# A change to a kernel

A Trainium2 kernel in raw Bass. Each change is traced through the code before it is run; then its result is given, and at the end why.

## The inputs

From the reference program:

~~~python
D_MODEL = 1024
BATCH = 1
SEQ = 128
DEPTH = 1
DEC_BATCH = 1
DEC_SEQ = 1024
PAST_LEN = 256
GRID_W = 64
MIX_WIDTH = D_MODEL
POOL_WIDTH = MIX_WIDTH // 4
POOL_WINDOWS = (2, 4, 8, 16)
N_POOL_GROUPS = len(POOL_WINDOWS)
POOL_GROUP = POOL_WIDTH // N_POOL_GROUPS
NA_WIDTH = MIX_WIDTH // 2
NA_HEAD_DIM = 64
NA_HEADS = NA_WIDTH // NA_HEAD_DIM
NA_ROWS = 8
NA_COLS = 16
Q_BLOCK = 128
DN_WIDTH = MIX_WIDTH - POOL_WIDTH - NA_WIDTH
DN_HEAD_DIM = 64
DN_HEADS = DN_WIDTH // DN_HEAD_DIM
DN_CONV = 4
DN_CHUNK = 64
N_EXPERTS = 16
N_EXPERT_GROUPS = 4
EXPERTS_PER_GROUP = N_EXPERTS // N_EXPERT_GROUPS
TOP_K = 2
D_EXPERT = 512
IN_SIZES = (POOL_WIDTH, NA_WIDTH, NA_WIDTH, NA_WIDTH, 3 * DN_WIDTH, DN_WIDTH, 2 * DN_HEADS, 2 * DN_HEADS)
IN_WIDTH = sum(IN_SIZES)
EPS = 1e-6
F32 = jnp.float32
kernel_name = 'hybrid_pool_natten_deltanet_moe_diffusion_step'
~~~

The reference program's inputs, by name, type and shape:

~~~text
x_prompt: float32 [1, 128, 1024]
x_sample: float32 [1, 1024, 1024]
cache_na_k: float32 [1, 1, 8, 256, 64]
cache_na_v: float32 [1, 1, 8, 256, 64]
state_dn: float32 [1, 1, 2, 4, 64, 64]
c: float32 [1, 1024]
c_ctx: float32 [1024]
norm1_g: float32 [1, 1024]
norm2_g: float32 [1, 1024]
w_ada: float32 [1, 1024, 6144]
b_ada: float32 [1, 6144]
w_in: float32 [1, 1024, 2832]
w_out: float32 [1, 1024, 1024]
w_pool: float32 [1, 4, 64, 64]
pool_scale: float32 [1, 256]
q_norm_g: float32 [1, 64]
k_norm_g: float32 [1, 64]
rpb: float32 [1, 8, 15, 31]
dn_conv_w: float32 [1, 4, 768]
dn_a_log: float32 [1, 2, 4]
dn_dt_bias: float32 [1, 2, 4]
dn_norm_g: float32 [1, 64]
w_router: float32 [1024, 16]
b_router: float32 [16]
w_gate: float32 [1, 16, 1024, 512]
w_up: float32 [1, 16, 1024, 512]
w_down: float32 [1, 16, 512, 1024]
~~~

## The kernel

This version passes the check below. Parts that the changes do not touch are left out, as marked.

~~~python
import concourse.bass as bass
from concourse import mybir
F32 = mybir.dt.float32
U32 = mybir.dt.uint32
F32R = mybir.dt.float32r
ALU = mybir.AluOpType
ACT = mybir.ActivationFunctionType
AX = mybir.AxisListType
P = 128
D = 1024
KD = D // P
CTX, LAT = 128, 1024
N_TOK = CTX + LAT
NT = N_TOK // P
POOL_W, NA_W, DN_W = 256, 512, 256
HEAD = 64
NA_H, DN_H = NA_W // HEAD, DN_W // HEAD
IN_W = POOL_W + 3 * NA_W + 3 * DN_W + DN_W + 4 * DN_H
PAST = 256
N_EXP, GRP, TOP = 16, 4, 2
# ... lines 21 to 34 left out
CAP = 256
UNITS = 6
UNIT_X, UNIT_H = 7, 6
OVER = (2 * N_TOK - 2 * CAP) // P
SLOTS = N_EXP * CAP + OVER * P
# ... lines 40 to 45 left out
ADA_EARLY = 2 * D // 512
ADA_ALL = 6 * D // 512
CST = {}
# ... lines 49 to 55 stand in the diff
THIRD = N_TOK // 3
def tile_of_third(v, t):
    return v[t // 3][:, :, (t % 3) * P:(t % 3 + 1) * P]
GROUPS = [(COL_Z, DN_W + 4 * DN_H, "zba", 0, 37880, 40056),
# ... lines 60 to 72 left out
    col, width = GROUPS[g][:2]
# ... lines 74 to 77 left out
def views(nc, s):
# ... lines 79 to 81 left out
    def view(at, *shape):
        n = 1
        for x in shape:
            n *= x
        assert at + n <= s.WORDS, (at, n)
        v = arena[:, at:at + n]
        if len(shape) == 2:
            v = v.rearrange("p (a b) -> p a b", a=shape[0])
        elif len(shape) == 3:
            v = v.rearrange("p (a b c) -> p a b c", a=shape[0], b=shape[1])
        return v
# ... lines 93 to 98 left out
    s.view = view
    s.cst = view(0, CST_W)
    cst = lambda name, *shape: view(CST[name][0], *(shape or (CST[name][1],)))
    s.ident, s.tri_f, s.tri_b, s.block = cst("ident"), cst("tri_f"), cst("tri_b"), cst("block")
    s.ident64, s.tri64 = cst("ident64"), cst("tri64", 3, HEAD)
# ... lines 104 to 110 stand in the diff
    s.gain1 = view(at, KD); at += 8
# ... lines 112 to 118 left out
    s.silu = view(at, KD, 2); at += 16
# ... lines 120 to 124 left out
    s.b_ada = view(30820, 2 * D)
# ... lines 126 to 135 left out
    for g, (_, width, _, _, x_at, high_at) in enumerate(GROUPS):
        s.w_whole.append(parts(f"w_whole{g}", x_at, KD, width, dtype=F32))
        s.w_low.append(parts(f"w_low{g}", x_at, KD, width))
        s.w_high.append(parts(f"w_high{g}", high_at, KD, width))
# ... lines 140 to 146 stand in the diff
    s.vc_tm = view(48116, 2, NA_W)
# ... lines 148 to 154 left out
    s.mod_late = [view(34400 + 512 * i, 512) for i in range(2)]
# ... lines 156 to 163 left out
    at = 26248
# ... lines 165 to 173 left out
        b.Y, b.kg, b.X, b.Z = b.diff, b.dec, view(at + 2560, 512), view(at + 3072, 512)
# ... lines 175 to 178 left out
    at = 37876
# ... lines 180 to 186 left out
    s.state = [view(at + 256 * i, 256) for i in range(4)]
# ... lines 188 to 199 left out
    s.x1 = view(42784, NT, D)
# ... lines 201 to 206 left out
    s.h2_ring = [view(40676 + D * i, D) for i in range(2)]
    s.g2_ring = [view(17408 + 4096 * i, KD, 512) for i in range(2)]
# ... lines 209 to 216 stand in the diff
    s.route = {}
    for name in ("score", "sel", "rank", "tmp", "mask", "weight", "off", "slot"):
# ... lines 219 to 221 left out
    for name in ("wsum", "hi", "lo"):
        s.route[name] = view(at, NT); at += NT
# ... lines 224 to 237 stand in the diff
    s.hid = [view(35840 + 1024 * i, 4, CAP) for i in range(2)]
    s.sg = [view(37888 + 256 * i, CAP) for i in range(2)]
    s.y_ring = [view(38400 + 1024 * i, D) for i in range(3)]
# ... lines 241 to 248 left out
    s.hid_whole = [view(38400 + 256 * i, CAP) for i in range(2)]
# ... lines 250 to 258 stand in the diff
    loaded, exp_done = sem("small_loaded"), sem("cond_exp_done")
    ada_in = [sem(f"ada_in{i}") for i in range(ADA_EARLY)]
    silu_done, rows_done, copied = sem("silu_done"), sem("mod_rows_done"), sem("mod_rows_copied")
    squared = sem("n1_squared")
    stored, turned, chain = sem("mod_rows_stored"), sem("mod_turned"), sem("mod_chain")
# ... lines 264 to 290 left out
        def _(act):
            act.wait_ge(loaded, 16 * 11)
            act.wait_ge(eps_set, 1)
            nc.scalar.activation(s.silu, s.cond, ACT.Silu).then_inc(silu_done, 1)
            for t in range(NT):
                act.wait_ge(s.x_in[t], 16)
                nc.scalar.activation(s.junk, s.x_all[:, t, :], ACT.Square, accum_out=s.ss[:, t:t + 1]).then_inc(squared, 1)
                act.wait_ge(squared, t + 1)
            nc.scalar.activation(s.rstd, s.ss, ACT.Sqrt, bias=s.epsc, scale=1.0 / D)
# ... lines 300 to 334 left out
    sem = s.sem
    rstd_done, high_done = sem("n1_rstd_done"), sem("n1_high")
    xn_ready, turned, act_out, dve_out = sem("xn_ready"), sem("xn_turned"), sem("n1_act_out"), sem("n1_dve_out")
# ... lines 338 to 341 left out
        def _(sp):
            load_projection(sp, s, d, 0)
        @block.scalar
        def _(act):
            for t in range(NT):
                act.wait_ge(turned, t + 1)
                c = 0 if t == 0 else 1
                for k in range(KD // 2):
                    ps = place(t)[k // 4][:, (k % 4) * P:(k % 4 + 1) * P]
                    nc.scalar.activation(tile_of_third(s.hT_whole, t)[:, k], ps, ACT.Identity, bias=s.mod_b1[:, k, c:c + 1],
                                         scale=s.mod_a1[:, k, c:c + 1]).then_inc(act_out, 1)
                act.wait_ge(act_out, 4 * (t + 1))
                act.wait_ge(dve_out, 4 * (t + 1))
                nc.scalar.copy(tile_of_third(s.hT_high, t), tile_of_third(s.hT_whole, t)).then_inc(high_done, 1)
        @block.gpsimd
        def _(pool):
            for t in range(NT):
                pool.wait_ge(high_done, t + 1)
                nc.gpsimd.tensor_tensor(tile_of_third(s.hT_low, t), tile_of_third(s.hT_whole, t),
                                        tile_of_third(s.hT_high, t).bitcast(F32), ALU.subtract)
# ... lines 362 to 382 left out
        def _(pe):
            for t in range(NT):
                pe.wait_ge(xn_ready, t + 1)
                if t >= 2:
                    pe.wait_ge(act_out, 4 * (t - 1))
                    pe.wait_ge(dve_out, 4 * (t - 1))
                for k in range(KD):
                    tr = nc.tensor.transpose(place(t)[k // 4][:, (k % 4) * P:(k % 4 + 1) * P],
                                             s.xn_ring[t % 3][:, k * P:(k + 1) * P], s.ident)
                tr.then_inc(turned, 1)
def stage_project(nc, s, d):
    sem = s.sem
    product, act_out, dve_out, padded, v_stored = sem("proj_product"), sem("proj_act_out"), sem("proj_dve_out"), sem("proj_padded"), s.out_sem["v_stored"]
# ... lines 396 to 400 left out
    for g, (_, width, kind, first, _, _) in enumerate(GROUPS):
# ... lines 402 to 413 left out
    LAST_DN, LAST_V = last_of[3], last_of[9]
# ... lines 415 to 419 left out
        first = LAST_DN + 3 - LAST_DN % 2
# ... lines 421 to 423 left out
        g, wc, (t0, n), _ = units[i]
# ... lines 425 to 441 left out
        def _(pool):
            for at, n in ((0, 1), (CONV_CTX + CTX, 3), (CONV_LAT + LAT, 2)):
                nc.gpsimd.memset(s.qkv_fm[:, :, at:at + n], 0.0).then_inc(padded, 1)
            pool.wait_ge(product, LAST_V + 1)
            for at, n in ((0, POOL_PAD), (POOL_CTX + CTX, POOL_PAD), (POOL_LAT + LAT, POOL_PAD)):
                nc.gpsimd.memset(s.pool_fm[:, :, at:at + n], 0.0)
# ... lines 448 to 516 left out
    sem = s.sem
    cache_in, gain_in = sem("cache_in"), sem("kgain_row_in")
    squared, summed, std_done, r_done = sem("qk_squared"), sem("qk_summed"), sem("qk_std_done"), sem("qk_r_done")
    scaled, turned, out = sem("qk_scaled"), sem("qk_turned"), sem("qk_out")
    kc_turned, kc_out, kn_done, kn_stored = sem("kc_turned"), sem("kc_out"), sem("kn_done"), s.out_sem["kn_stored"]
# ... lines 522 to 525 left out
        def _(sp):
            for i in range(2):
                rows = slice(i * P, (i + 1) * P)
                sp.dma_start(s.kc_tm[:, i, :].rearrange("p (h d) -> p h d", h=NA_H),
                             d["cache_na_k"][0, 0, :, rows, :].rearrange("h p d -> p h d")).then_inc(cache_in, 16)
                sp.dma_start(s.vc_tm[:, i, :].rearrange("p (h d) -> p h d", h=NA_H),
                             d["cache_na_v"][0, 0, :, rows, :].rearrange("h p d -> p h d")).then_inc(cache_in, 16)
            sp.dma_start(s.kgain_row, d["k_norm_g"].to_broadcast([P, HEAD])).then_inc(gain_in, 16)
            sp.wait_ge(kn_done, 1)
            sp.dma_start(d["out_k"][0, 0].rearrange("h p d -> p h d"),
                         s.kn_ctx.rearrange("p (h d) -> p h d", h=NA_H)).then_inc(kn_stored, 16)
            sp.wait_ge(kn_stored, 16)
# ... lines 538 to 585 left out
def query_tiles():
    out = []
    rows, kh = LAT // GRID, 8
    for i in range(rows // 2):
        first = [min(max(r - kh // 2, 0), rows - kh) for r in (2 * i, 2 * i + 1)]
# ... lines 591 to 594 left out
def stage_attention(nc, s, d):
    sem = s.sem
# ... lines 597 to 603 stand in the diff
    J, Q = len(pairs), len(tiles)
# ... lines 605 to 613 left out
        t, r0, n, _ = tiles[q]
# ... lines 615 to 625 left out
        at = 2 * (j % 4) + par
        return v[:, at:at + 1]
    with nc.Block() as block:
        @block.sync
        def _(sp):
            load_late(sp, s, d, 0)
            for h in range(NA_H):
                if h >= 4:
                    sp.wait_ge(neg_max, 2 * Q * (h // 2 - 1))
                    sp.wait_ge(bias_ready, h - 3)
                for a in range(2):
                    src = bass.AP(tensor=d["rpb_rows"].tensor, offset=(h * 15 + 1 - a) * RPB_ROW + 15,
                                  ap=[[RPB_W - 1, GRID], [RPB_ROW, 14], [1, GRID]])
# ... lines 639 to 645 stand in the diff
                nc.gpsimd.tensor_tensor(b, s.colmask.unsqueeze(1).to_broadcast([P, 14, GRID]), b, ALU.subtract).then_inc(chain, 1)
# ... lines 647 to 651 left out
                pool.wait_ge(chain, 3 * h + 3)
# ... lines 653 to 666 stand in the diff
                n = min(len(blocks(pairs[j][1])), 4) * P
                act.wait_ge(turned, 2 * j + 2 - par)
                nc.scalar.copy(s.wT[par][:, 0:n], flipped(par)[:, 0:n]).then_inc(act_out, 1)
# ... lines 670 to 815 left out
    sem = s.sem
# ... lines 817 to 825 left out
    half = (slice(0, HEAD), slice(HEAD, P))
# ... lines 827 to 851 left out
            def link(ins):
                done[0] += 1
                ins.then_inc(chain, 1)
                dve.wait_ge(chain, done[0])
# ... lines 856 to 998 left out
    sem = s.sem
    both = lambda name: [sem(f"{name}_{x}") for x in "ab"]
    state_in, state_out, start, counts_in, pool_chain = sem("state_in"), s.out_sem["state_out"], sem("dn_start"), sem("counts_in"), sem("windows_chain")
    spread, gram, l_turned, x_turned, y_half, y_made, z_half, z_made, w_made = [both(n) for n in (
        "spread", "gram", "l_turned", "x_turned", "y_half", "y_made", "z_half", "z_made", "w_made")]
    diff, capped, l_ready, att_ready, m_ready, z_ready, y_ready = [both(n) for n in (
        "diff", "capped", "l_ready", "att_ready", "m_ready", "z_ready", "y_ready")]
# ... lines 1006 to 1010 left out
    half = (slice(0, HEAD), slice(HEAD, P))
# ... lines 1012 to 1030 left out
        return bass.AP(tensor=v.tensor, offset=v.offset + 8 * t[0] + 4 * order(n)[0],
                       ap=[list(v.ap[0]), [8 * (t[1] - t[0]) + 4 * (order(n)[1] - order(n)[0]), 2], [1, 4], [0, HEAD]])
    def of_tiles(v, n):
        t = tiles(n)
        return bass.AP(tensor=v.tensor, offset=v.offset + 256 * t[0], ap=[list(v.ap[0]), [256 * (t[1] - t[0]), 2], [HEAD, 4], [1, HEAD]])
# ... lines 1036 to 1038 left out
        return bass.AP(tensor=v.tensor, offset=v.offset, ap=[list(v.ap[0]), [tile_col(t[1]) - tile_col(t[0]), 2], [CONV_ROW, 2], [1, P]])
# ... lines 1040 to 1068 left out
            def link(ins):
                linked[0] += 1
                ins.then_inc(pool_chain, 1)
                pool.wait_ge(pool_chain, linked[0])
# ... lines 1073 to 1496 left out
def stage_output(nc, s, d):
    sem = s.sem
    wp_in, mapped, pool_out = sem("w_pool_in"), sem("pool_mapped"), sem("pool_out")
    gain_in, squared, summed, std_done, chain, z_turned, z_done = [sem("fin_" + n) for n in ("gain", "sq", "sum", "std", "chain", "z_turned", "z")]
    finished, turned, dn_out = sem("dn_finished"), sem("mix_turned"), sem("mix_out")
# ... lines 1502 to 1508 stand in the diff
    sides = (slice(0, HEAD), slice(HEAD, P))
# ... lines 1510 to 1515 left out
    with nc.Block() as block:
        @block.sync
        def _(sp):
# ... lines 1519 to 1524 left out
            for half in range(2):
                sp.dma_start(s.w_out[:, :, half * 512:(half + 1) * 512], wv[:, :, half * 512:(half + 1) * 512]).then_inc(w_in[half], 16)
            for c in range(2):
# ... lines 1528 to 1533 stand in the diff
                    sp.wait_ge(added, t - 1)
                src = d["x_prompt"][0] if t == 0 else d["x_sample"][0, (t - 1) * P:t * P, :]
                sp.dma_start(s.xr_ring[t % 2], src).then_inc(x_in[t % 2], 16)
                if t == 1:
                    sp.wait_ge(finished, 1)
                    sp.wait_ge(z_turned, len(z_fills))
                    for c in range(2):
                        sp.dma_start(s.b2_row[:, c, :], d["mod_rows"][c:c + 1, 3 * D:4 * D].to_broadcast([P, D])).then_inc(rows_in, 16)
                        sp.dma_start(s.a2_row[:, c, :], d["mod_rows"][c:c + 1, 4 * D:5 * D].to_broadcast([P, D])).then_inc(rows_in, 16)
                    sp.dma_start(s.n2_row, d["norm2_g"].to_broadcast([P, D])).then_inc(rows_in, 16)
                    sp.dma_start(s.w_router, d["w_router"].rearrange("(k p) e -> p k e", p=P)).then_inc(rows_in, 16)
                if t >= 3:
                    store_h2(t - 3)
# ... lines 1547 to 1553 stand in the diff
            act.wait_ge(summed, 1)
            nc.scalar.activation(s.fin_r, s.fin_r, ACT.Sqrt, bias=s.epsc, scale=1.0 / (HEAD * HEAD)).then_inc(std_done, 1)
            for i, (c, (_, t0, n)) in enumerate(maps):
                act.wait_ge(mapped, i + 1)
                nc.scalar.activation(s.o_poolT[:, c, t0:t0 + n], s.bank[i][:, 0:n], ACT.Copy, scale=s.pscale[:, c:c + 1]).then_inc(pool_out, 1)
# ... lines 1559 to 1646 left out
        def _(dve):
            def link(ins):
                links[0] += 1
                ins.then_inc(chain, 1)
                dve.wait_ge(chain, links[0])
# ... lines 1652 to 1668 left out
            def norm(t):
# ... lines 1670 to 1672 left out
                if t == 0:
                    dve.wait_ge(rows_in, 96)
                    for i in range(2):
# ... lines 1676 to 1682 stand in the diff
                                               ALU.mult, ALU.mult).then_inc(h_half, 1)
                dve.wait_ge(h_half, t + 1)
                nc.vector.tensor_tensor(s.h2_ring[t % 2], s.h2_ring[t % 2], s.b2_row[:, c, :], ALU.add).then_inc(h_ready, 1)
# ... lines 1686 to 1706 left out
def stage_route(nc, s, d):
    sem = s.sem
# ... lines 1709 to 1715 stand in the diff
        def _(sp):
            sp.dma_start(s.b_router, d["b_router"].rearrange("(a e) -> a e", a=1).to_broadcast([P, N_EXP])).then_inc(b_in, 16)
# ... lines 1718 to 1730 stand in the diff
            act.wait_ge(wide_set, 1)
            nc.scalar.copy(s.silu_wide[:, :, 0:2], s.silu).then_inc(wide_done, 1)
            for i in range(2):
                act.wait_ge(g2_done, i + 1)
                nc.scalar.copy(s.g2_part[i], s.bank[i]).then_inc(g2_out, 1)
        @block.tensor
        def _(pe):
            pe.wait_ge(mask_ready, 1)
            nc.tensor.matmul(s.bank[5][:, 0:NT * N_EXP], s.before, R["mask"], start=True, stop=True)
            nc.tensor.matmul(s.bank[6][:, 0:NT * N_EXP], s.ones, R["mask"], start=True, stop=True).then_inc(counted, 1)
            pe.wait_ge(g2_in, 32)
            pe.wait_ge(wide_done, 1)
            for i in range(2):
                for k in range(KD):
                    j = k % 4
# ... lines 1746 to 1760 stand in the diff
            def link(ins):
                done[0] += 1
                ins.then_inc(chain, 1)
                dve.wait_ge(chain, done[0])
# ... lines 1765 to 1825 left out
            n_col = SLOTS // P
# ... lines 1827 to 1845 stand in the diff
                                         s.count[:, 0:OVER].unsqueeze(2).to_broadcast([P, OVER, N_EXP]), ALU.is_le))
            link(nc.vector.tensor_reduce(R["tmp"][:, 0:OVER], wide, AX.X, ALU.add))
# ... lines 1848 to 1859 stand in the diff
    if kind == "w_down":
        half = j % 2
# ... lines 1862 to 1867 left out
def stage_experts(nc, s, d):
    sem = s.sem
    high_done, low_done, first_half = sem("unit_high"), sem("unit_low"), sem("first_half")
# ... lines 1871 to 1877 stand in the diff
# ... lines 1878 to 1888 left out
    with nc.Block() as block:
        @block.sync
        def _(sp):
            for j in range(UNIT_X, N_UNITS):
                multiplied(sp, j - UNIT_X)
# ... lines 1894 to 1906 stand in the diff
# ... lines 1907 to 1924 left out
            for e in range(N_EXP):
# ... lines 1926 to 1936 left out
                if e + 1 < N_EXP:
# ... lines 1938 to 1954 stand in the diff
# ... lines 1955 to 1957 left out
                nc.vector.tensor_tensor(s.unit_low[j % UNIT_X], s.unit_x[j % UNIT_X], s.unit_high[j % UNIT_H].bitcast(F32), ALU.subtract).then_inc(low_done, 1)
            def turned_out(e):
                for i in range(2):
                    for b in range(2):
                        dve.wait_ge(rows_high, 4 * e + 2 * i + b + 1)
                        cols = slice(i * P, (i + 1) * P)
# ... lines 1964 to 1972 left out
            for e in range(N_EXP):
# ... lines 1974 to 1988 left out
                for i in range(2):
# ... lines 1990 to 1997 stand in the diff
                nc.tensor.matmul(out, w[0], x[0], start=first, stop=False)
                nc.tensor.matmul(out, w[0], x[1], start=False, stop=False)
                return nc.tensor.matmul(out, w[1], x[0], start=False, stop=last)
            def turn(e):
# ... lines 2002 to 2008 stand in the diff
                                                 s.hg_rows[:, i, k * P:(k + 1) * P], s.ident)
                    tr.then_inc(turned, 1)
            def gate_up_half(e, h):
# ... lines 2012 to 2014 left out
                for k, f in order:
                    for w in range(2):
                        cols = slice(f * P, (f + 1) * P)
# ... lines 2018 to 2024 left out
            def down(e):
                j = UNITS * e + 4
                pe.wait_ge(low_done, j + 2)
                for i in range(2):
                    rows = slice(i * P, (i + 1) * P)
# ... lines 2030 to 2036 stand in the diff
                            pe.wait_ge(hid_high, FB * e + f + 1)
                            pe.wait_ge(hid_low, FB * e + f + 1)
                        for half in range(2):
                            cols = slice(half * 512, (half + 1) * 512)
# ... lines 2041 to 2054 left out
def stage_further(nc, s, d):
    n_over = nc.values_load(s.over_table[0:1, OVER:OVER + 1], min_val=0, max_val=OVER)
    first = N_EXP * CAP
    FB = FF // P
    Wv = [s.we_ring[j].rearrange("p (k n) -> p k n", n=(FF, FF, D)[j]) for j in range(3)]
# ... lines 2060 to 2067 stand in the diff
                @block.sync
                def _(sp):
                    e = sp.value_load(s.over_table[0:1, bass.ds(o, 1)], min_val=0, max_val=N_EXP - 1)
                    for j, kind in enumerate(kinds):
# ... lines 2072 to 2080 stand in the diff
                    pool.wait_ge(idx_in, 1)
# ... lines 2082 to 2087 stand in the diff
                    for k in range(KD):
                        tr = nc.tensor.transpose(s.bank[k // 4][:, (k % 4) * P:(k % 4 + 1) * P], s.hg[0][:, 0, k * P:(k + 1) * P], s.ident)
                    tr.then_inc(turned, 1)
# ... lines 2091 to 2105 left out
                def _(act):
                    act.wait_ge(turned, 1)
                    for half in range(2):
                        nc.scalar.copy(s.hgT[0][:, 4 * half:4 * half + 4, 0:P], s.bank[half].rearrange("p (a b) -> p a b", a=4)).then_inc(out, 1)
                    for f in range(FB):
                        act.wait_ge(gate_up, f + 1)
                        nc.scalar.activation(s.further_gate[:, f, :], s.bank[2 + f][:, 0:P], ACT.Silu).then_inc(silu_done, 1)
                @block.vector
                def _(dve):
# ... lines 2115 to 2171 stand in the diff
    same = (i[:, None] // HEAD) == (i[None, :] // HEAD)
    out = {
# ... lines 2174 to 2176 left out
        "block": same,
# ... lines 2178 to 2186 stand in the diff
    reads = (a > b, a < b, a > b)
# ... lines 2188 to 2201 left out
    return np.concatenate([np.asarray(out[n], np.float32) for n in CST], axis=1)
def pool_counts():
    import numpy as np
    out = np.ones((P, 2, POOL_ROW), np.float32)
    for g, win in enumerate((2, 4, 8, 16)):
        for at, n in ((POOL_CTX, CTX), (POOL_LAT, LAT)):
            t = np.arange(n)
            count = np.clip(t + win - win // 2, 0, n) - np.clip(t - win // 2, 0, n)
# ... lines 2210 to 2216 stand in the diff
    "norm1_g": (1, D), "norm2_g": (1, D), "w_ada": (1, D, 6 * D), "b_ada": (1, 6 * D), "w_in": (1, D, IN_W),
# ... lines 2218 to 2222 left out
def declare(nc, inputs):
# ... lines 2224 to 2229 left out
    for name, a in own.items():
# ... lines 2231 to 2246 stand in the diff
    s.unit_in = [nc.alloc_semaphore(f"unit_in{i}") for i in range(UNIT_X)]
# ... lines 2248 to 2250 left out
    s.bank = [psum[:, 512 * i:512 * (i + 1)] for i in range(8)]
    s.grams = [psum[:, 512 * (3 * i + 1):512 * (3 * i + 3)].rearrange("p (a b) -> p a b", a=8) for i in range(2)]
    s.conv = psum[:, 2048:2048 + CONV_ROW - 3]
    s.pair = [psum[:, 1024 * i:1024 * (i + 1)] for i in range(4)]
# ... lines 2255 to 2257 left out
    def sem(name):
        held.append(nc.alloc_semaphore(name))
        return held[-1]
    s.sem = sem
# ... lines 2262 to 2264 left out
def kernel(**inputs):
# ... lines 2266 to 2268 left out
    arrays, d, outs, s = declare(nc, inputs)
# ... lines 2270 to 2273 stand in the diff
~~~

## The check

Each version is built for the chip and then run in the instruction-level simulator with its race detector on. The run must end, and the outputs must be finite and agree with the reference within bounds. A version can fail by a data race, a semaphore race, a deadlock, NaN or inf, wrong values, a read of memory that it has not written, or a refusal by the build. The simulator fills memory that was never written with NaN and refuses most reads of bytes that still belong to an earlier tile. The race detector takes semaphore waits and drains, with what follows from them, as order. Queue order serves between TensorE's matmuls and transposes, except in the row-tile case below; on another engine it does not order a compute instruction's write after an earlier compute instruction's read, whatever the distance. It also counts as data races, when nothing orders them, two engines on one PSUM bank and 32-partition quadrant, reads included; two matmuls from different row tiles of one tiling mode into one bank and quadrant; and two Pool instructions in which different Q7 cores both read or both write the same 16 partitions, the cores being counted from each operand's start partition. A wait on an engine's compute instruction covers its earlier compute instructions. Most reads of SBUF or PSUM bytes last written under another tensor's name are refused, padding included.

## Change 1, to the kernel above

~~~diff
--- before.py
+++ after.py
@@ -49,7 +49,7 @@
 _at = 0
 for _name, _n in (("ident", P), ("tri_f", P), ("tri_b", P), ("block", P), ("ident64", HEAD), ("tri64", 3 * HEAD),
                   ("cap", 3 * HEAD), ("floor", 3 * HEAD), ("level", 6 * 3 * HEAD), ("colmask", GRID), ("before", P), ("ones", P),
-                  ("grid16", 16), ("token", NT), ("count", P), ("pick", 2)):
+                  ("grid16", 16), ("token", NT), ("count", P), ("pick", 2), ("spare", 1)):
     CST[_name] = (_at, _n)
     _at += _n
 CST_W = _at
@@ -104,7 +104,7 @@
     s.cap, s.floor = cst("cap", 3, HEAD), cst("floor", 3, HEAD)
     s.level = [view(CST["level"][0] + 192 * b, 3, HEAD) for b in range(6)]
     s.colmask, s.before, s.ones = cst("colmask"), cst("before"), cst("ones")
-    s.grid16, s.token, s.count, s.pick = cst("grid16"), cst("token"), cst("count"), cst("pick")
+    s.grid16, s.token, s.count, s.pick, s.spare = cst("grid16"), cst("token"), cst("count"), cst("pick"), cst("spare")
     at = CST_W
     s.mod_a1 = view(at, KD, 2); at += 16
     s.mod_b1 = view(at, KD, 2); at += 16
@@ -140,7 +140,6 @@
     s.x_all = view(21604, NT, D)
     s.xn_ring = [view(30820 + 1024 * i, D) for i in range(3)]
     s.junk = view(33892, D)
-    s.zero_rows = view(11776, D // 2)
     s.qT = view(37876, 4, N_TOK)
     s.kT = view(42484, 4, N_TOK)
     s.kcT = view(47092, 4, PAST)
@@ -209,8 +208,7 @@
     at = 52000
     s.b_router = view(at, N_EXP); at += 16
     s.slot_idx = view(at, SLOTS // P).bitcast(U32); at += SLOTS // P
-    s.slot_hi, s.slot_lo = [view(at + NT * i, NT).bitcast(U32) for i in range(2)]; at += 2 * NT
-    s.w_hi, s.w_lo = [view(at + NT * i, NT) for i in range(2)]; at += 2 * NT
+    s.slot_w, s.slot_w_ctx = [view(at + SLOTS // P * i, SLOTS // P) for i in range(2)]; at += 2 * (SLOTS // P)
     s.over_table = view(at, OVER + 1).bitcast(U32); at += OVER + 1
     assert at <= 52736
     at = 27648
@@ -224,14 +222,16 @@
     for name in ("total", "over", "o16", "cum"):
         s.route[name] = view(at, N_EXP); at += N_EXP
     s.over_cmp = view(at, OVER, N_EXP); at += OVER * N_EXP
-    s.pair_slot = view(at, 2, NT); at += 2 * NT
+    s.pair_slot, s.pair_w = [view(at + 2 * NT * i, 2, NT) for i in range(2)]; at += 4 * NT
+    s.slot_empty, s.slot_num = [view(at + SLOTS // P * i, SLOTS // P) for i in range(2)]; at += 2 * (SLOTS // P)
     s.pair_int, s.pair_col, s.pair_row = [view(at + 2 * NT * i, 2 * NT).bitcast(U32) for i in range(3)]; at += 6 * NT
     s.pair_colf, s.pair_rowf = [view(at + 2 * NT * i, 2 * NT) for i in range(2)]; at += 4 * NT
     s.in_row = view(at, 2 * NT, P); at += 2 * NT * P
-    s.in_col = view(at, 2 * NT, SLOTS // P); at += 2 * NT * (SLOTS // P)
-    s.silu_wide = view(at, KD, 32); at += 32 * KD
-    s.g2_part = [view(at + 512 * i, 512) for i in range(2)]; at += 1024
-    assert at <= 34400, at
+    s.in_col, s.id_col, s.w_col = [view(at + 2 * NT * (SLOTS // P) * i, 2 * NT, SLOTS // P) for i in range(3)]; at += 6 * NT * (SLOTS // P)
+    assert at <= 35424, at
+    s.silu_wide = view(35428, KD, 32)
+    s.g2_part = [view(35684 + 512 * i, 512) for i in range(2)]
+    s.g2_bias = view(36708, D)
     s.we_ring = [view(3072 + 4096 * i, 4096) for i in range(6)]
     s.hg = [view(27648 + 2048 * i, 2, D) for i in range(2)]
     s.hgT = [view(31744 + 2048 * i, KD, CAP) for i in range(2)]
@@ -250,9 +250,9 @@
     s.y_rows = [view(38912 + 1024 * i, D) for i in range(3)]
     s.further_gate = view(41472, 4, P)
     s.further_idx = view(41984, 1).bitcast(U32)
-    s.g2_row = view(12288, 2, D)
-    s.y_hi = [view(14336 + D * i, D) for i in range(3)]
-    s.y_lo = [view(17408 + D * i, D) for i in range(3)]
+    s.g2_row = view(42784, 2, D)
+    s.y_ctx = view(44832, D)
+    s.further_w = view(45856, 1)
     s.big_a = view(37876, NT * DN_W)
 def stage_modulation(nc, s, d):
     sem = s.sem
@@ -597,7 +597,7 @@
     bias_in, bias_ready = [sem(f"bias_in{i}") for i in range(4)], sem("bias_ready")
     scored, neg_max, weighted = sem("at_scored"), sem("at_neg_max"), sem("at_weighted")
     turned, act_out, dve_out = sem("at_turned"), sem("at_act_out"), sem("at_dve_out")
-    part_max, zero_set, rows_zeroed = sem("at_part_max"), sem("zero_rows_set"), sem("rows_zeroed")
+    part_max = sem("at_part_max")
     inverse, mixed, mixed_read, chain = [sem("at_" + n) for n in ("inverse", "mixed", "mixed_read", "chain")]
     tiles = query_tiles()
     pairs = [(hp, q) for hp in range(NA_H // 2) for q in range(len(tiles))]
@@ -639,7 +639,6 @@
                     sp.dma_start(s.bias[h % 4][a * GRID:(a + 1) * GRID], src).then_inc(bias_in[h % 4], 16)
         @block.gpsimd
         def _(pool):
-            nc.gpsimd.memset(s.zero_rows, 0.0).then_inc(zero_set, 1)
             def masked_bias(h):
                 b, m = s.bias[h % 4], s.bias_mid[h % 4]
                 pool.wait_ge(bias_in[h % 4], 32 * (h // 4 + 1))
@@ -653,14 +652,8 @@
                 nc.gpsimd.nop().then_inc(bias_ready, 1)
             for h in range(4):
                 masked_bias(h)
-            pool.wait_ge(zero_set, 1)
-            zeros = s.zero_rows.unsqueeze(1).to_broadcast([P, 2, D // 2])
-            for i in range(OVER):
-                pool.dma_start(d["slot_rows"][(N_EXP * CAP) + i * P:(N_EXP * CAP) + (i + 1) * P, :].rearrange("p (a b) -> p a b", a=2),
-                               zeros).then_inc(rows_zeroed, 16)
             for h in range(4, NA_H):
                 masked_bias(h)
-            pool.wait_ge(rows_zeroed, 16 * OVER)
         @block.scalar
         def _(act):
             def turned_out(j, par):
@@ -1502,7 +1495,7 @@
     w_in, g_in, x_in = [sem(f"w_out_in{i}") for i in range(2)], sem("g1_in"), [sem(f"xr_in{i}") for i in range(2)]
     product, gated, added = sem("out_product"), sem("out_gated"), sem("out_added")
     rows_in, n2_squared, n2_std, n2_rstd, a_done, h_half, h_ready = [sem("n2_" + n) for n in ("in", "sq", "std", "rstd", "a", "half", "ready")]
-    h_stored = [sem(f"h2_stored{i}") for i in range(2)]
+    h_stored, x_stored = [sem(f"h2_stored{i}") for i in range(2)], s.out_sem["x1_stored"]
     h_turned, h_act, h_dve, logits_done = sem("h2_turned"), sem("h2_act_out"), sem("h2_dve_out"), sem("logits_done")
     o4 = s.o_dn.rearrange("p t (h d) -> p (t h) d", h=DN_H)
     sq4 = s.big_a.rearrange("p (t d) -> p t d", d=HEAD)
@@ -1528,6 +1521,10 @@
                 sp.dma_start(s.g1_row[:, c, :], d["mod_rows"][c:c + 1, 2 * D:3 * D].to_broadcast([P, D])).then_inc(g_in, 16)
             def store_h2(t):
                 sp.wait_ge(h_ready, t + 1)
+                sp.dma_start(d["y_rows"][t * P:(t + 1) * P, :], s.x1[:, t, :]).then_inc(x_stored, 16)
+                if t == 0:
+                    sp.dma_start(d["y_rows"][N_TOK:N_TOK + P, :], s.x1[:, t, :]).then_inc(x_stored, 16)
+                    sp.dma_start(d["h2_rows"][N_TOK:N_TOK + P, :], s.h2_ring[0]).then_inc(h_stored[0], 16)
                 sp.dma_start(d["h2_rows"][t * P:(t + 1) * P, :], s.h2_ring[t % 2]).then_inc(h_stored[t % 2], 16)
             for t in range(NT):
                 if t >= 2:
@@ -1547,7 +1544,8 @@
             for t in range(NT - 3, NT):
                 store_h2(t)
             for i in range(2):
-                sp.wait_ge(h_stored[i], 16 * len(range(i, NT, 2)))
+                sp.wait_ge(h_stored[i], 16 * (len(range(i, NT, 2)) + 1 - i))
+            sp.wait_ge(x_stored, 16 * (NT + 1))
         @block.scalar
         def _(act):
             nc.scalar.activation(s.big_a, s.o_dn.rearrange("p t c -> p (t c)"), ACT.Square).then_inc(squared, 1)
@@ -1676,7 +1674,7 @@
                         nc.vector.scalar_tensor_tensor(s.a2_row[:, i, :], s.a2_row[:, i, :], 1.0, s.n2_row, ALU.add, ALU.mult).then_inc(a_done, 1)
                     dve.wait_ge(a_done, 2)
                 if t >= 2:
-                    dve.wait_ge(h_stored[t % 2], 16 * (t // 2))
+                    dve.wait_ge(h_stored[t % 2], 16 * (t // 2 + 1 - t % 2))
                     dve.wait_ge(h_turned, t - 1)
                 dve.wait_ge(n2_rstd, t + 1)
                 nc.vector.scalar_tensor_tensor(s.h2_ring[t % 2], s.x1[:, t, :], s.rstd[:, t:t + 1], s.a2_row[:, c, :],
@@ -1709,7 +1707,7 @@
     b_in, sig_done, chain, mask_ready, counted = [sem("rt_" + n) for n in ("bias", "sig", "chain", "mask", "counted")]
     cols_ready, rows_ready, listed = sem("slot_cols_ready"), sem("slot_rows_ready"), sem("slots_listed")
     wide_set, wide_done, g2_out = sem("wide_set"), sem("wide_done"), sem("g2_part_out")
-    g2_in, b_in2, g2_done, g2_summed, g2_ready, g2_stored = [sem("g2_" + n) for n in ("ada_in", "bias_in", "done", "summed", "ready", "stored")]
+    g2_in, b_in2, g2_done, g2_summed, g2_ready = [sem("g2_" + n) for n in ("ada_in", "bias_in", "done", "summed", "ready")]
     R = s.route
     with nc.Block() as block:
         @block.sync
@@ -1718,13 +1716,9 @@
             for i in range(2):
                 cols = slice(5 * D + i * 512, 5 * D + (i + 1) * 512)
                 sp.dma_start(s.g2_ring[i], d["w_ada"][0].rearrange("(k p) n -> p k n", p=P)[:, :, cols]).then_inc(g2_in, 16)
-                sp.dma_start(s.mod_late[i][0:2, :], d["b_ada"][:, cols].to_broadcast([2, 512])).then_inc(b_in2, 16)
+            sp.dma_start(s.g2_bias, d["b_ada"][:, 5 * D:6 * D].to_broadcast([P, D])).then_inc(b_in2, 16)
             for j in range(UNIT_X):
                 load_unit(sp, s, d, j)
-            sp.wait_ge(g2_ready, 2)
-            for i in range(2):
-                sp.dma_start(d["mod_rows"][:, 5 * D + i * 512:5 * D + (i + 1) * 512], s.mod_late[i][0:2, :]).then_inc(g2_stored, 16)
-            sp.wait_ge(g2_stored, 32)
         @block.scalar
         def _(act):
             nc.scalar.activation(R["score"], s.bank[7][:, 0:NT * N_EXP], ACT.Sigmoid).then_inc(sig_done, 1)
@@ -1746,15 +1740,20 @@
                     mm = nc.tensor.matmul(s.bank[i][32 * j:32 * (j + 1), :], s.silu_wide[:, k, :], s.g2_ring[i][:, k, :],
                                           start=(k < 4), stop=(k >= 4))
                 mm.then_inc(g2_done, 1)
-            for i in range(2):
-                pe.wait_ge(g2_out, i + 1)
-                nc.tensor.matmul(s.bank[2 + i][0:2, :], s.pick, s.g2_part[i], start=True, stop=True).then_inc(g2_summed, 1)
+            for c in range(2):
+                for i in range(2):
+                    pe.wait_ge(g2_out, i + 1)
+                    if c == 1:
+                        pe.wait_ge(g2_ready, i + 1)
+                    nc.tensor.matmul(s.bank[2 + i], s.pick[:, c:c + 1].to_broadcast([P, P]), s.g2_part[i], start=True, stop=True).then_inc(g2_summed, 1)
             pe.wait_ge(cols_ready, 1)
-            for i in range(2 * NT):
-                if i % NT == 0:
+            for out, col in ((s.bank[4], s.id_col), (s.bank[0], s.w_col)):
+                if out is s.bank[0]:
+                    pe.wait_ge(cols_ready, 2)
+                for i in range(2 * NT):
                     pe.wait_ge(rows_ready, i // NT + 1)
-                mm = nc.tensor.matmul(s.bank[4][:, 0:SLOTS // P], s.in_row[:, i, :], s.in_col[:, i, :], start=(i == 0), stop=(i == 2 * NT - 1))
-            mm.then_inc(listed, 1)
+                    mm = nc.tensor.matmul(out[:, 0:SLOTS // P], s.in_row[:, i, :], col[:, i, :], start=(i == 0), stop=(i == 2 * NT - 1))
+                mm.then_inc(listed, 1)
         @block.vector
         def _(dve):
             done = [0]
@@ -1827,19 +1826,24 @@
             tt(s.in_col, s.pair_colf.unsqueeze(2).to_broadcast([P, pairs, n_col]), s.count[:, 0:n_col].unsqueeze(1).to_broadcast([P, pairs, n_col]), ALU.is_equal)
             for which in range(2):
                 part = slice(which * NT, (which + 1) * NT)
-                link(nc.vector.tensor_tensor(s.in_col[:, part], s.in_col[:, part], s.token.unsqueeze(2).to_broadcast([P, NT, n_col]), ALU.mult))
+                link(nc.vector.tensor_tensor(s.id_col[:, part], s.in_col[:, part], s.token.unsqueeze(2).to_broadcast([P, NT, n_col]), ALU.mult))
             nc.vector.nop().then_inc(cols_ready, 1)
             for which in range(2):
                 part = slice(which * NT, (which + 1) * NT)
                 nc.vector.tensor_tensor(s.in_row[:, part], s.pair_rowf[:, part].unsqueeze(2).to_broadcast([P, NT, P]),
                                         s.count.unsqueeze(1).to_broadcast([P, NT, P]), ALU.is_equal).then_inc(rows_ready, 1)
-            link(nc.vector.tensor_copy(s.slot_hi, hi))
-            link(nc.vector.tensor_copy(s.slot_lo, lo))
             tt(t16(R["tmp"]), t16(R["slot"]), hi.unsqueeze(2).to_broadcast([P, NT, N_EXP]), ALU.is_equal)
             tt(R["rank"], R["weight"], R["tmp"], ALU.mult)
-            link(nc.vector.tensor_reduce(s.w_hi, t16(R["rank"]), AX.X, ALU.add))
+            link(nc.vector.tensor_reduce(s.pair_w[:, 0], t16(R["rank"]), AX.X, ALU.add))
             tt(R["rank"], R["weight"], R["rank"], ALU.subtract)
-            link(nc.vector.tensor_reduce(s.w_lo, t16(R["rank"]), AX.X, ALU.add))
+            link(nc.vector.tensor_reduce(s.pair_w[:, 1], t16(R["rank"]), AX.X, ALU.add))
+            nc.vector.tensor_tensor(s.w_col, s.in_col, s.pair_w.rearrange("p a b -> p (a b)").unsqueeze(2).to_broadcast([P, pairs, n_col]),
+                                    ALU.mult).then_inc(cols_ready, 1)
+            dve.wait_ge(listed, 1)
+            number = s.bank[4][:, 0:n_col]
+            link(nc.vector.tensor_scalar(s.slot_empty, number, 0.0, s.spare, ALU.is_equal, ALU.mult))
+            link(nc.vector.scalar_tensor_tensor(s.slot_num, number, -1.0, s.slot_empty, ALU.add, ALU.add))
+            nc.vector.tensor_copy(s.slot_idx, s.slot_num)
             ex = R["rank"][:, 0:OVER].rearrange("p (a b) -> p a b", b=1)
             wide = s.over_cmp
             link(nc.vector.tensor_tensor(wide, R["cum"].unsqueeze(1).to_broadcast([P, OVER, N_EXP]),
@@ -1848,12 +1852,16 @@
             link(nc.vector.tensor_scalar(R["tmp"][:, 0:OVER], R["tmp"][:, 0:OVER], float(N_EXP - 1), None, ALU.min))
             nc.vector.tensor_copy(s.over_table[:, 0:OVER], R["tmp"][:, 0:OVER])
             nc.vector.tensor_copy(s.over_table[:, OVER:OVER + 1], R["cum"][:, N_EXP - 1:N_EXP])
-            dve.wait_ge(listed, 1)
-            nc.vector.tensor_copy(s.slot_idx, s.bank[4][:, 0:SLOTS // P])
-            dve.wait_ge(b_in2, 32)
-            for i in range(2):
-                dve.wait_ge(g2_summed, i + 1)
-                nc.vector.tensor_tensor(s.mod_late[i][0:2, :], s.bank[2 + i][0:2, :], s.mod_late[i][0:2, :], ALU.add).then_inc(g2_ready, 1)
+            dve.wait_ge(b_in2, 16)
+            for c in range(2):
+                for i in range(2):
+                    cols = slice(i * 512, (i + 1) * 512)
+                    dve.wait_ge(g2_summed, 2 * c + i + 1)
+                    nc.vector.tensor_tensor(s.g2_row[:, c, cols], s.bank[2 + i], s.g2_bias[:, cols], ALU.add).then_inc(g2_ready, 1)
+            dve.wait_ge(listed, 2)
+            link(nc.vector.tensor_scalar(s.slot_w_ctx, s.slot_num, CTX - 0.5, None, ALU.is_lt))
+            link(nc.vector.tensor_tensor(s.slot_w_ctx, s.slot_w_ctx, s.bank[0][:, 0:n_col], ALU.mult))
+            nc.vector.tensor_tensor(s.slot_w, s.bank[0][:, 0:n_col], s.slot_w_ctx, ALU.subtract)
 def unit_source(d, j):
     e, half = j // UNITS, (j % UNITS) // 2 % 2
     kind = ("w_gate", "w_up", "w_gate", "w_up", "w_down", "w_down")[j % UNITS]
@@ -1871,7 +1879,7 @@
     gathered, turned, rows_high, rows_low = sem("gathered"), sem("hg_turned"), sem("rows_high"), sem("rows_low")
     gate_up, silu_done, hid_done = sem("gate_up"), sem("hid_silu"), sem("hid_done")
     hid_high, hid_low, down_done = sem("hid_high"), sem("hid_low"), sem("down_done")
-    y_act, y_dve, y_stored = sem("y_act"), sem("y_dve"), [sem(f"y_stored{i}") for i in range(3)]
+    y_dve, y_half, y_added = sem("y_dve"), sem("y_half"), s.out_sem["y_added"]
     FB, KH = FF // P, KD // 2
     N_UNITS = UNITS * N_EXP
     def high(j, n):
@@ -1894,13 +1902,26 @@
                 load_unit(sp, s, d, j)
         @block.gpsimd
         def _(pool):
-            for e in range(N_EXP):
+            def gather(e):
                 if e >= 1:
                     pool.wait_ge(turned, 2 * e)
                 for i in range(2):
                     nc.gpsimd.indirect_dma_start(out=s.hg_rows[:, i, :], out_offset=None, in_=d["h2_rows"],
                                                  in_offset=bass.IndirectOffsetOnAxis(ap=s.slot_idx[:, 2 * e + i:2 * e + i + 1], axis=0)
                                                  ).then_inc(gathered, 16)
+            gather(0)
+            gather(1)
+            for e in range(N_EXP):
+                if e + 2 < N_EXP:
+                    gather(e + 2)
+                for i in range(2):
+                    v = 2 * e + i
+                    pool.wait_ge(y_dve, v + 1)
+                    if v >= 1:
+                        pool.wait_ge(y_added, 16 * v)
+                    nc.gpsimd.indirect_dma_start(out=d["y_rows"], out_offset=bass.IndirectOffsetOnAxis(ap=s.slot_idx[:, v:v + 1], axis=0),
+                                                 in_=s.y_rows[v % 3], in_offset=None, compute_op=ALU.add).then_inc(y_added, 16)
+            pool.wait_ge(y_added, 16 * 2 * N_EXP)
         @block.scalar
         def _(act):
             def split(j):
@@ -1938,17 +1959,6 @@
                     turned_out(e + 1)
                 split(UNITS * (e + 1))
                 split(UNITS * (e + 1) + 1)
-                for i in range(2):
-                    v = 2 * e + i
-                    act.wait_ge(down_done, v + 1)
-                    if v >= 3:
-                        act.wait_ge(y_stored[v % 3], 16 * (v // 3))
-                    nc.scalar.copy(s.y_rows[v % 3][:, 0:512], s.bank[2 * i]).then_inc(y_act, 1)
-                    act.wait_ge(y_act, v + 1)
-                    act.wait_ge(y_dve, v + 1)
-                    act.dma_start(d["slot_rows"][v * P:(v + 1) * P, :], s.y_rows[v % 3]).then_inc(y_stored[v % 3], 16)
-            for i in range(3):
-                act.wait_ge(y_stored[i], 16 * len(range(i, 2 * N_EXP, 3)))
         @block.vector
         def _(dve):
             def split(j):
@@ -1990,8 +2000,15 @@
                     v = 2 * e + i
                     dve.wait_ge(down_done, v + 1)
                     if v >= 3:
-                        dve.wait_ge(y_stored[v % 3], 16 * (v // 3))
-                    nc.vector.tensor_copy(s.y_rows[v % 3][:, 512:1024], s.bank[2 * i + 1]).then_inc(y_dve, 1)
+                        dve.wait_ge(y_added, 16 * (v - 2))
+                    y, w = s.y_rows[v % 3], s.slot_w[:, v:v + 1]
+                    nc.vector.scalar_tensor_tensor(y, s.pair[i], w, s.g2_row[:, 1, :], ALU.mult, ALU.mult).then_inc(y_half if i == 0 else y_dve, 1)
+                    if i == 0:
+                        if e >= 1:
+                            dve.wait_ge(y_dve, v)
+                        nc.vector.scalar_tensor_tensor(s.y_ctx, s.pair[i], s.slot_w_ctx[:, v:v + 1], s.g2_row[:, 0, :], ALU.mult, ALU.mult).then_inc(y_half, 1)
+                        dve.wait_ge(y_half, 2 * e + 2)
+                        nc.vector.tensor_tensor(y, y, s.y_ctx, ALU.add).then_inc(y_dve, 1)
         @block.tensor
         def _(pe):
             def three(out, w, x, first, last):
@@ -2002,7 +2019,6 @@
                 pe.wait_ge(gathered, 32 * (e + 1))
                 for i in range(2):
                     if e >= 2:
-                        pe.wait_ge(y_act, 2 * (e - 2) + i + 1)
                         pe.wait_ge(y_dve, 2 * (e - 2) + i + 1)
                     for k in range(KD):
                         tr = nc.tensor.transpose(s.bank[2 * i + k // 4][:, (k % 4) * P:(k % 4 + 1) * P],
@@ -2030,7 +2046,6 @@
                     if e + 1 < N_EXP:
                         pe.wait_ge(rows_low, 4 * (e + 1) + 2 * (i + 1))
                     elif e >= 1:
-                        pe.wait_ge(y_act, 2 * (e - 1) + i + 1)
                         pe.wait_ge(y_dve, 2 * (e - 1) + i + 1)
                     for f in range(FB):
                         if i == 0:
@@ -2060,8 +2075,8 @@
     kinds = ("w_gate", "w_up", "w_down")
     sem = s.sem
     idx_in, w_in, rows_in, turned, out = sem("fu_idx"), sem("fu_w"), sem("fu_rows"), sem("fu_turned"), sem("fu_out")
-    gate_up, silu_done, hid_ready, down, y_ready, stored = [sem("fu_" + n) for n in ("gate_up", "silu", "hid", "down", "y", "stored")]
-    counted = [idx_in, w_in, turned, out, gate_up, silu_done, hid_ready, down, y_ready, stored]
+    gate_up, silu_done, hid_ready, down, y_ready, stored, w_ready = [sem("fu_" + n) for n in ("gate_up", "silu", "hid", "down", "y", "stored", "weight")]
+    counted = [idx_in, w_in, turned, out, gate_up, silu_done, hid_ready, down, y_ready, stored, w_ready]
     with nc.If(n_over > 0):
         with nc.Fori(0, OVER) as o:
             with nc.Block() as block:
@@ -2072,9 +2087,6 @@
                         src = d[kind][0].rearrange("e (k p) n -> p (e k) n", p=P)
                         k = src.shape[1] // N_EXP
                         sp.dma_start(Wv[j], src[:, bass.ds(e * k, k), :]).then_inc(w_in, 16)
-                    sp.wait_ge(y_ready, 4)
-                    sp.dma_start(d["slot_rows"][bass.ds(first + o * P, P), :], s.y_ring[0]).then_inc(stored, 16)
-                    sp.wait_ge(stored, 16)
                 @block.gpsimd
                 def _(pool):
                     nc.gpsimd.tensor_copy(s.further_idx, s.slot_idx[:, bass.ds(first // P + o, 1)]).then_inc(idx_in, 1)
@@ -2082,6 +2094,10 @@
                     nc.gpsimd.indirect_dma_start(out=s.hg[0][:, 0, :], out_offset=None, in_=d["h2_rows"],
                                                  in_offset=bass.IndirectOffsetOnAxis(ap=s.further_idx, axis=0)).then_inc(rows_in, 16)
                     pool.wait_ge(rows_in, o * 16 + 16)
+                    pool.wait_ge(y_ready, 2)
+                    nc.gpsimd.indirect_dma_start(out=d["y_rows"], out_offset=bass.IndirectOffsetOnAxis(ap=s.further_idx, axis=0),
+                                                 in_=s.y_ring[0], in_offset=None, compute_op=ALU.add).then_inc(stored, 16)
+                    pool.wait_ge(stored, 16)
                 @block.tensor
                 def _(pe):
                     pe.wait_ge(rows_in, o * 16 + 16)
@@ -2115,57 +2131,17 @@
                     for f in range(FB):
                         dve.wait_ge(silu_done, f + 1)
                         nc.vector.tensor_tensor(s.hid[0][:, f, 0:P], s.further_gate[:, f, :], s.bank[2 + f][:, P:2 * P], ALU.mult).then_inc(hid_ready, 1)
+                    nc.vector.tensor_copy(s.further_w, s.slot_w[:, bass.ds(first // P + o, 1)]).then_inc(w_ready, 1)
+                    dve.wait_ge(w_ready, 1)
                     dve.wait_ge(down, 1)
                     for half in range(2):
-                        nc.vector.tensor_copy(s.y_ring[0][:, half * 512:(half + 1) * 512], s.bank[6 + half]).then_inc(y_ready, 2)
+                        cols = slice(half * 512, (half + 1) * 512)
+                        nc.vector.scalar_tensor_tensor(s.y_ring[0][:, cols], s.bank[6 + half], s.further_w, s.g2_row[:, 1, cols],
+                                                       ALU.mult, ALU.mult).then_inc(y_ready, 1)
             for one in counted:
                 nc.sync.sem_clear(one)
             nc.all_engine_barrier()
     nc.end_ifs()
-def stage_combine(nc, s, d):
-    sem = s.sem
-    g_in, in_hi, in_lo = sem("g2_in"), [sem(f"y_hi{i}") for i in range(3)], [sem(f"y_lo{i}") for i in range(3)]
-    weighted, summed, gated, ready, stored = sem("y_weighted"), sem("y_summed"), sem("y_gated"), sem("y_ready"), s.out_sem["y_out"]
-    with nc.Block() as block:
-        @block.sync
-        def _(sp):
-            for c in range(2):
-                sp.dma_start(s.g2_row[:, c, :], d["mod_rows"][c:c + 1, 5 * D:6 * D].to_broadcast([P, D])).then_inc(g_in, 16)
-            for t in range(NT):
-                sp.wait_ge(ready, t + 1)
-                dst = d["out_y_prompt"][0] if t == 0 else d["out_y_sample"][0, (t - 1) * P:t * P, :]
-                sp.dma_start(dst, s.x1[:, t, :]).then_inc(stored, 16)
-            sp.wait_ge(stored, 16 * NT)
-        @block.gpsimd
-        def _(pool):
-            for t in range(NT):
-                if t >= 3:
-                    pool.wait_ge(ready, t - 2)
-                for buf, idx, got in ((s.y_hi, s.slot_hi, in_hi), (s.y_lo, s.slot_lo, in_lo)):
-                    nc.gpsimd.indirect_dma_start(out=buf[t % 3], out_offset=None, in_=d["slot_rows"],
-                                                 in_offset=bass.IndirectOffsetOnAxis(ap=idx[:, t:t + 1], axis=0)).then_inc(got[t % 3], 16)
-        @block.scalar
-        def _(act):
-            for t in range(NT):
-                a = s.y_hi[t % 3]
-                act.wait_ge(in_hi[t % 3], 16 * (t // 3 + 1))
-                nc.scalar.activation(a, a, ACT.Copy, scale=s.w_hi[:, t:t + 1]).then_inc(weighted, 1)
-        @block.vector
-        def _(dve):
-            dve.wait_ge(g_in, 32)
-            def mixed(t):
-                a, b = s.y_hi[t % 3], s.y_lo[t % 3]
-                dve.wait_ge(weighted, t + 1)
-                dve.wait_ge(in_lo[t % 3], 16 * (t // 3 + 1))
-                nc.vector.scalar_tensor_tensor(a, b, s.w_lo[:, t:t + 1], a, ALU.mult, ALU.add).then_inc(summed, 1)
-                dve.wait_ge(summed, t + 1)
-                nc.vector.tensor_tensor(a, a, s.g2_row[:, min(t, 1), :], ALU.mult).then_inc(gated, 1)
-            mixed(0)
-            for t in range(NT):
-                if t + 1 < NT:
-                    mixed(t + 1)
-                dve.wait_ge(gated, t + 1)
-                nc.vector.tensor_tensor(s.x1[:, t, :], s.x1[:, t, :], s.y_hi[t % 3], ALU.add).then_inc(ready, 1)
 def constants():
     import numpy as np
     i = np.arange(P)
@@ -2178,9 +2154,10 @@
         "before": i[:, None] < i[None, :],
         "ones": np.ones((P, P)),
         "grid16": np.tile(np.arange(16) * CAP, (P, 1)),
+        "spare": i[:, None] + N_TOK + 1,
         "count": np.tile(np.arange(P), (P, 1)),
         "pick": i[:, None] % 32 == np.arange(2)[None, :],
-        "token": np.arange(NT)[None, :] * P + i[:, None],
+        "token": np.arange(NT)[None, :] * P + i[:, None] + 1,
     }
     a, b = (i % HEAD)[:, None], np.arange(HEAD)[None, :]
     out["ident64"] = a == b
@@ -2210,7 +2187,7 @@
             out[HEAD * (g % 2):HEAD * (g % 2 + 1), g // 2, at:at + n] = 1.0 / count
     return out
 STAGES = [stage_modulation, stage_norm1, stage_project, stage_heads, stage_attention,
-          stage_dn_prepare, stage_dn_scan, stage_output, stage_route, stage_experts, stage_further, stage_combine]
+          stage_dn_prepare, stage_dn_scan, stage_output, stage_route, stage_experts, stage_further]
 IN_SHAPES = {
     "x_prompt": (1, CTX, D), "x_sample": (1, LAT, D), "cache_na_k": (1, 1, NA_H, PAST, HEAD),
     "cache_na_v": (1, 1, NA_H, PAST, HEAD), "state_dn": (1, 1, 2, DN_H, HEAD, HEAD), "c": (1, D), "c_ctx": (D,),
@@ -2231,16 +2208,16 @@
         a = np.ascontiguousarray(a)
         arrays[f"in_{name}"] = a
         d[name] = nc.dram_tensor(f"in_{name}", a.shape, F32, kind="ExternalInput").ap()
-    outs = [("out_y_prompt", (1, CTX, D)), ("out_y_sample", (1, LAT, D)), ("out_k", (1, 1, NA_H, CTX, HEAD)),
+    outs = [("out_y", (N_TOK + P, D)), ("out_k", (1, 1, NA_H, CTX, HEAD)),
             ("out_v", (1, 1, NA_H, CTX, HEAD)), ("out_state", (1, 1, 2, DN_H, HEAD, HEAD))]
     for name, shape in outs:
         d[name] = nc.dram_tensor(name, shape, F32, kind="ExternalOutput").ap()
     d["rpb_rows"] = nc.dram_tensor("rpb_rows", (NA_H * 15, RPB_ROW), F32).ap()
     d["mod_rows"] = nc.dram_tensor("mod_rows", (2, 6 * D), F32).ap()
-    d["h2_rows"] = nc.dram_tensor("h2_rows", (N_TOK, D), F32).ap()
-    d["slot_rows"] = nc.dram_tensor("slot_rows", (SLOTS, D), F32).ap()
+    d["h2_rows"] = nc.dram_tensor("h2_rows", (N_TOK + P, D), F32).ap()
+    d["y_rows"] = d["out_y"]
     s = Store()
-    s.out_sem = {name: nc.alloc_semaphore(name) for name in ("v_stored", "kn_stored", "state_out", "y_out")}
+    s.out_sem = {name: nc.alloc_semaphore(name) for name in ("v_stored", "kn_stored", "state_out", "x1_stored", "y_added")}
     s.x_in = [nc.alloc_semaphore(f"x_in{i}") for i in range(NT)]
     s.late_in = [nc.alloc_semaphore(f"late_in{i}") for i in range(3)]
     s.w_loaded = [nc.alloc_semaphore(f"w_in_loaded{i}") for i in range(len(GROUPS))]
@@ -2270,4 +2247,5 @@
     for stage in STAGES:
         run_stage(nc, s, d, stage)
     r = run_bass_kernel_spmd(nc, [arrays], core_ids=[0])
-    return tuple(r.results[0][name] for name in outs)
+    y, k, v, state = [r.results[0][name] for name in outs]
+    return y[None, 0:CTX], y[None, CTX:N_TOK], k, v, state
~~~

### Trace

1. Hunks in order.
- Constants: `spare` (width 1) joins `CST`, so `CST_W` grows by one. `token` becomes index + 1.
- Views: `zero_rows`, `slot_hi/lo` and `w_hi/lo` go. `slot_w`, `slot_w_ctx`, `pair_w`, `slot_empty`, `slot_num`, `id_col`, `w_col`, `g2_bias` at 36708, `g2_row` at 42784, `y_ctx` at 44832 and `further_w` at 45856 come.
- Attention: the memset, its DMAs and the `rows_zeroed` waits go.
- Output: `x1` and a padding block are stored to `y_rows` and `h2_rows`; the counts of `h_stored` change and `x_stored` is new.
- Route: `g2` is computed on all partitions into banks 2 and 3 in two rounds (`g2_summed`, `g2_ready`). The slot list is made twice, in banks 4 and 0 (`listed`, `cols_ready`).
- Experts: results are scattered with accumulate (`y_half`, `y_dve`, `y_added`).
- Further: weighting and scatter (`w_ready`, `stored`).
- Combine is removed; DRAM tensors and outputs are renamed.

2. Space. `OVER` = (2304 - 512)/128 = 14, `SLOTS` = 4096 + 1792 = 5888, `SLOTS // P` = 46. `CST_W` = 512 + 64 + 192·3 + 1152 + 64 + 256 + 16 + 9 + 128 + 2 + 1 = 2780 words, below the 3072 where `we_ring` starts; the small views between are partly left out. The list region is 52000 + 16 + 46 + 92 + 15 = 52169, under 52736.
The route area from 27648: eight tables of 144 (1152), 27, 64, 224, 36 + 36, 92, 108, 72, 2304 and 3·828 = 2484. These printed shapes sum to 6599, ending at 34247, about 1177 words (4.6 KiB) under the asserted 35424. Lines 219 to 221 are left out, but the assertion holds on the printed sizes. `silu_wide` ends at 35684, `g2_part` at 36708, `g2_bias` at 37732: no overlap.

3. Does `g2_row` at 42784 destroy `x1`, which is at 42784 too? `x1` is now stored to `y_rows` in the output stage, and `sp.wait_ge(x_stored, 16 * (NT + 1))` ends that block: 9 tiles plus one padding store is 10 increments of 16, as waited. The only printed later readers of `x1` were in the removed combine stage. The overlap is harmless.

4. Output counts. At t = 0 `h_stored[0]` gets 32, at t = 1 `h_stored[1]` gets 16. DVE at t = 2 waits 16·(1 + 1 - 0) = 32, at t = 3 16·(1 + 1 - 1) = 16, at t = 4 48, at t = 8 16·5 = 80. Each equals everything issued so far on that semaphore, because the next store waits `h_ready`, which follows the DVE wait. The last waits are 16·6 = 96 and 16·4 = 64: five even tiles plus one, and four odd. They match. `x1[:, t, :]` is read after `h_ready` t + 1, and the DVE instruction that reads it to form `h2_ring` waited on `n2_rstd`, behind the statistics of the same tile.

5. Empty slots. A slot that no pair claims sums to 0, so `slot_empty` = 1·spare = p + 1153, and `slot_num` = 0 - 1 + p + 1153 = 1152 + p. This is within the 1280 rows and distinct per partition, so one scatter repeats no index among its empty slots. A real slot gives token + 1 - 1. The padding rows of both DRAM tensors are written in `store_h2(0)`. The values close.

6. Route, the tensor queue, as it now stands:
`for c in range(2): for i in range(2): pe.wait_ge(g2_out, i + 1); if c == 1: pe.wait_ge(g2_ready, i + 1); matmul(...).then_inc(g2_summed, 1)`.
Then `pe.wait_ge(cols_ready, 1)` and the list matmuls, whose last one does `mm.then_inc(listed, 1)`.
Trips: c = 0, i = 0 writes bank 2, `g2_summed` = 1. c = 0, i = 1 writes bank 3, `g2_summed` = 2. c = 1, i = 0 waits for `g2_ready >= 1`. Nothing later on the tensor queue is reached until that holds, so `listed` is 0.

7. Who increments `g2_ready`? In the stage the increment stands in one place: the vector loop `nc.vector.tensor_tensor(s.g2_row[:, c, cols], ...).then_inc(g2_ready, 1)`. The scalar block increments `g2_out`, and the sync block lost its use of `g2_ready`. The semaphore is fetched in this stage by `sem("g2_" + n)`.
Where is that loop on the vector queue? In order the queue has: the `id_col` products, `cols_ready` by a nop, the `in_row` compares with `rows_ready`, the `pair_w` sums, the `w_col` product (`cols_ready` = 2), then `dve.wait_ge(listed, 1)`. Only after that come `slot_empty`, `slot_num`, `slot_idx`, the overflow table, `dve.wait_ge(b_in2, 16)` and the `g2_ready` loop.

8. Could the vector queue pass `listed >= 1` first? `listed` is incremented only by the list matmuls, after the c = 1 trips. The tensor engine's matmuls start in program order and the waits belong to their queue, so these matmuls cannot overtake the wait on `g2_ready`. Each side waits for the other:
- tensor: needs `g2_ready` 1, which the vector queue gives after `listed` 1;
- vector: needs `listed` 1, which the tensor queue gives after `g2_ready` 1 and 2.
The old code avoided the cycle, since both `g2_summed` matmuls needed only `g2_out`, and DVE's wait on `listed` had no tensor wait behind it. The new wait at c = 1 closes the cycle. It depends on no timing: `g2_out` reaches 2 from the scalar queue, and then both queues stand still for good. The lines left out of the vector block, 1765 to 1825, come before the printed tail, so they would have to hold an increment of `g2_ready` to break it; the semaphore has only this use in the printed tail and in the old code's, which waited for exactly 2.

9. Remaining route items. Bank 0 for the weights follows the scalar read of it, because the tensor queue waited `g2_out`. The broadcast `pick[:, c:c + 1]` is a stationary operand of step 0 in the free dimension, and its dim 0 still steps one row, as the Trainium skill's SBUF page asks of partitions.

10. Experts. The scatter for v waits `y_dve` v + 1 and `y_added` 16·v, so accumulates are one at a time, which the DMA page requires for accumulates on the same bytes. The ring of three is released at `16 * (v - 2)`, v = 3 waiting 16, the first scatter. Odd v is incremented by the one instruction, even v by the sum after `y_half` = 2e + 2. Accumulate is on GpSimd, where that feature belongs. These close, but are never reached.

11. Further. `further_w` is copied, `w_ready` waited, and `y_ready` reaches 2 before the scatter, with `stored` waited before the clear. This also lies behind the stall.

12. Weighing. No race or bad value is found in attention or output, which run before route. The route stage holds a wait cycle between the tensor and vector queues, certain on every schedule. The forecast is that the run stops in `stage_route`, with PE on `g2_ready` and DVE on `listed`.

Verdict before the run: it deadlocks (chance of passing: 3 in 100).

### Result

The version deadlocked.

~~~text
DeadlockException: Deadlock detected!
simulate(): machine quiescent with 17 timeline(s) still parked — deadlock:
  Core 0: DVE waits for PE, PE waits for DVE.
  The program has branches, so an instruction said to be still to come may never run.
  Core 0: DVE is stuck at I-11763 (TensorScalarPtr, kernel.py:1844): slo
~~~

## Trying a fix

Steps 6 to 8 hold. The message's DVE at I-11763, TensorScalarPtr, kernel.py:1844, cut after "slo", is the `slot_empty` instruction behind `dve.wait_ge(listed, 1)`; PE is at `g2_ready`. Moving the whole `g2_row` loop ahead of that wait supplies both rounds and keeps bank reuse guarded.

~~~diff
--- before.py
+++ after.py
@@ -1840,4 +1840,10 @@
             nc.vector.tensor_tensor(s.w_col, s.in_col, s.pair_w.rearrange("p a b -> p (a b)").unsqueeze(2).to_broadcast([P, pairs, n_col]),
                                     ALU.mult).then_inc(cols_ready, 1)
+            dve.wait_ge(b_in2, 16)
+            for c in range(2):
+                for i in range(2):
+                    cols = slice(i * 512, (i + 1) * 512)
+                    dve.wait_ge(g2_summed, 2 * c + i + 1)
+                    nc.vector.tensor_tensor(s.g2_row[:, c, cols], s.bank[2 + i], s.g2_bias[:, cols], ALU.add).then_inc(g2_ready, 1)
             dve.wait_ge(listed, 1)
             number = s.bank[4][:, 0:n_col]
@@ -1853,10 +1859,4 @@
             nc.vector.tensor_copy(s.over_table[:, 0:OVER], R["tmp"][:, 0:OVER])
             nc.vector.tensor_copy(s.over_table[:, OVER:OVER + 1], R["cum"][:, N_EXP - 1:N_EXP])
-            dve.wait_ge(b_in2, 16)
-            for c in range(2):
-                for i in range(2):
-                    cols = slice(i * 512, (i + 1) * 512)
-                    dve.wait_ge(g2_summed, 2 * c + i + 1)
-                    nc.vector.tensor_tensor(s.g2_row[:, c, cols], s.bank[2 + i], s.g2_bias[:, cols], ALU.add).then_inc(g2_ready, 1)
             dve.wait_ge(listed, 2)
             link(nc.vector.tensor_scalar(s.slot_w_ctx, s.slot_num, CTX - 0.5, None, ALU.is_lt))
~~~

DVE now needs only `g2_summed` 1 to 4 and `b_in2` 16 in the loop. PE gives 1 and 2 freely, then 3 and 4 after `g2_ready` 1 and 2, and goes on to `listed`; `cols_ready` and `rows_ready` were raised earlier. No space changes. The risk is a fault in the experts or further stages, which the stall kept unrun, above all the accumulating scatters or a left-out view. Chance of passing: 77 in 100.

The patched version passed the check.

The pass confirms that DVE can give both `g2_ready` counts before it waits for `listed`, and it covers the experts stage that the forecast feared, as far as the check goes. The body of the further stage runs only where `n_over > 0`, and nothing printed shows whether it ran; the patched version was not run on a chip. The patch cures the fault. It adds an order: DVE now reads the slot list only after all four `g2_row` sums and `b_in2`, while the list matmuls wait for the first two sums, as they did before the patch. Issuing the bank 4 list matmuls before the `c == 1` products looks possible too, but is untested.

## Why change 1 failed

The deciding rule comes from the code: each engine's waits hold back its own later instructions, so an increment that stands behind a wait cannot help to satisfy that wait. Before the change banks 2 and 3 were each written once by the summing products, so PE needed no release of these banks from DVE on its way to `listed`. A chip would hang too; the Trainium skill's hang page lists unsatisfiable semaphore waits as a cause (not run).

The trace in hindsight. Steps 6 to 8 decided it, with the cause that the message supports.
Step 2 is false in "108" and "72": `pair_int`, `pair_col`, `pair_row` take 6·9 = 54 and `pair_colf`, `pair_rowf` 4·9 = 36. It is also false in "36 + 36": `pair_slot` and `pair_w` together take 36. The printed sum is 6473, not "6599", ending at 34121, not "34247", which leaves 1303 words (5.1 KiB), not "1177 words (4.6 KiB)". The conclusion stands.
Step 8 relied on left-out lines 1765 to 1825 holding no increment of `g2_ready`; the message settles that doubt. The failing run did not reach the stages of steps 10 and 11; the patched version ran the experts stage and passed, and whether the guarded body of `stage_further` ran is not shown.

To carry over. When a change adds a wait, for instance so that a PSUM bank can be reused, list what that engine's queue still owes behind the wait, and check whether the releasing engine waits for any of it, directly or through another engine, before its increment.
